# A change to a kernel

A Trainium2 kernel in raw Bass. Each change is traced through the code before it is run; then its result is given, and at the end why.

## The inputs

From the reference program:

~~~python
D_MODEL = 1024
BATCH = 1
SEQ = 1024
DEPTH = 1
N_MIXERS = 2
N_META = 16
CHUNK = 64
FRONT_PAD = CHUNK - N_META
MLSTM_HEADS = 4
MLSTM_DQK = 128
MLSTM_DV = 256
GLA_HEADS = 4
GLA_DK = 128
GLA_DV = 256
GLA_GATE_RANK = 16
GLA_TAU = 16.0
N_GROUPS = 4
EXPERTS_PER_GROUP = 8
N_EXPERTS = N_GROUPS * EXPERTS_PER_GROUP
TOP_K = 2
D_EXPERT = 512
MOE_BLOCK = 128
DEEPNORM_ALPHA = (2.0 * DEPTH) ** 0.25
DEEPNORM_BETA = (8.0 * DEPTH) ** -0.25
LN_EPS = 1e-5
NEG = -1e30
kernel_name = "hybrid_mlstm_gla_hier_moe_deepnorm"
~~~

The reference program's inputs, by name, type and shape:

~~~text
x: float32 [1, 1024, 1024]
meta_tokens: float32 [16, 1024]
l0_w_in: float32 [1024, 3080]
l0_b_gates: float32 [8]
l0_head_norm_w: float32 [1024]
l0_w_out: float32 [1024, 1024]
l0_ln1_g: float32 [1024]
l0_ln1_b: float32 [1024]
l0_w_group: float32 [1024, 4]
l0_b_group: float32 [4]
l0_w_router: float32 [1024, 32]
l0_b_router: float32 [32]
l0_w_gate: float32 [32, 1024, 512]
l0_w_up: float32 [32, 1024, 512]
l0_w_down: float32 [32, 512, 1024]
l0_ln2_g: float32 [1024]
l0_ln2_b: float32 [1024]
l1_w_in: float32 [1024, 3088]
l1_w_gate_up: float32 [16, 512]
l1_b_gate: float32 [512]
l1_head_norm_w: float32 [1024]
l1_w_out: float32 [1024, 1024]
l1_ln1_g: float32 [1024]
l1_ln1_b: float32 [1024]
l1_w_group: float32 [1024, 4]
l1_b_group: float32 [4]
l1_w_router: float32 [1024, 32]
l1_b_router: float32 [32]
l1_w_gate: float32 [32, 1024, 512]
l1_w_up: float32 [32, 1024, 512]
l1_w_down: float32 [32, 512, 1024]
l1_ln2_g: float32 [1024]
l1_ln2_b: float32 [1024]
~~~

## The kernel

This version passes the check below. Parts that the changes do not touch are left out, as marked.

~~~python
import concourse.bass as bass
from concourse import mybir
F32 = mybir.dt.float32
F32R = mybir.dt.float32r
BF16 = mybir.dt.bfloat16
I32 = mybir.dt.int32
U32 = mybir.dt.uint32
ALU = mybir.AluOpType
ACT = mybir.ActivationFunctionType
AX = mybir.AxisListType.X
P = 128
D = 1024
KC = D // P
NMETA = 16
T = 1024
NT = T // P
# ... lines 17 to 20 left out
DV = 256
QSCALE = DQ ** -0.5
ALPHA = 2.0 ** 0.25
EPS = 1e-5
NEG = -1e30
GROUPS = 4
PER_GROUP = 8
NE = 32
# ... lines 29 to 33 left out
ITEMS = NE + EXTRA
# ... lines 35 to 37 left out
K_TILES = ((0, 3), (3, 6), (6, 8))
# ... lines 39 to 53 left out
def build(nc, hcat, w_in, b_gates, head_norm_w, w_out, ln1_g, ln1_b, w_group, b_group, w_router,
# ... lines 55 to 60 left out
    ys = nc.dram_tensor("expert_rows", (2 * T, D), F32).ap()
# ... lines 62 to 64 left out
    offsets = {}
    def at(name, shape, dt=F32):
        n = 1
        for s in shape[1:]:
            n *= s
        t = nc.alloc_sbuf_tensor_at(name, list(shape), dt, offset=cursor[0])
        offsets[name] = cursor[0]
        cursor[0] += (n * (2 if dt == BF16 else 4) + 31) // 32 * 32
        assert cursor[0] <= nc.sbuf_usable_end, (name, cursor[0])
        return t
    ident = at("ident", [P, P])
    identb = at("identb", [P, P], BF16)
    maskb = at("maskb", [P, P], BF16)
# ... lines 78 to 84 stand in the diff
    hnw = at("hnw", [P, KC])
    wg_raw = at("wg_raw", [P, KC, 2 * H])
# ... lines 87 to 106 left out
    lst = at("lst", [P, 2, 6])
# ... lines 108 to 111 left out
    r_iota = at("r_iota", [P, P])
# ... lines 113 to 119 left out
    wts = at("wts", [P, NT, 2])
    fsum = at("fsum", [P, NT, 2])
    fneg = at("fneg", [P, NT])
    fsq = at("fsq", [P, NT])
    fvar = at("fvar", [P, NT])
    frs = at("frs", [P, NT])
    ftmp = at("ftmp", [P, NT])
# ... lines 127 to 157 left out
    vext = [at(f"vext{i}", [P, H, DV + 1]) for i in range(2)]
# ... lines 159 to 171 left out
    r_kn = at("r_kn", [P, 4, NT, 2])
    r_eq = at("r_eq", [P, NT, 2, EXTRA], BF16)
    def over(t, name, shape, dt=F32):
        return nc.alloc_sbuf_tensor_at(name, list(shape), dt, offset=offsets[t])
# ... lines 176 to 188 left out
    xg = [at(f"xg{i}", [P, D]) for i in range(2)]
# ... lines 190 to 195 left out
    yt = [at(f"yt{i}", [P, D]) for i in range(2)]
    tix = [at(f"tix{i}", [P, 1], I32) for i in range(2)]
    dix = [at(f"dix{i}", [P, 1], I32) for i in range(2)]
# ... lines 199 to 218 left out
    r_g4 = at("r_g4", [P, NT, GROUPS])
    r_s = at("r_s", [P, 4, NT])
    cursor[0] = offsets["qsT"]
# ... lines 222 to 225 left out
    assert cursor[0] <= offsets["r_kn"]
    cursor[0] = offsets["qsT"]
    r_ohrx = at("r_ohrx", [P, NT, 2, P], BF16)
    cursor[0] = offsets["qsT"]
    r_pr = at("r_pr", [P, NT, 2, NE], BF16)
    r_c8 = at("r_c8", [P, NT, 2, 8])
    assert cursor[0] <= offsets["r_kn"]
    hh = [over(("raw1", "whi0")[n // 4], f"hh{n}", [P, 4, D])[:, n % 4, :] for n in range(NT)]
# ... lines 234 to 242 stand in the diff
    N_BANK = (4, 5)
    U_BANK = (6, 7)
    Z_BANK = (0, 1, 4, 5)
    LIST_COLS = slice(0, NE)
    RANK_COLS = slice(64, 64 + NE)
    COUNT_COLS = slice(128, 128 + NE)
    CC_COLS = slice(384, 384 + NL)
# ... lines 250 to 259 left out
    e_lo = [sem(f"e_lo{k}") for k in range(3)]
# ... lines 261 to 267 left out
    tix_ready = [sem(f"tix_ready{s}") for s in range(2)]
    dix_ready = [sem(f"dix_ready{s}") for s in range(2)]
    scattered = [sem(f"scattered{s}") for s in range(2)]
    rows_landed = [sem(f"rows_landed{n}") for n in range(NT)]
    names = """wg_in small_in xm_landed ln1_in consts xT_mm x_hi x_lo wg_hi wg_lo wo_hi wo_lo grow_mm grow_cp
        gtok_mm g_cols g_logs b_mm aT_mm m_rows mb_mm g_arg gate_exp
        wi_arg wi_exp cm_split wi_split cm_in wi_in hi_done lo_done unit_mm unit_cp
        v_mm v_cp ones_ready kx_mm ks_done ksm_done e_mm ew_done s_mm sw_done b_row_mm qs_done n_mm num_done
        u_mm c_done rs_done nn_done gated_done ot_mm o_hi o_lo y_mm z_done h1_done h1_scale h1_mm ht_mm ht_cp lg_mm lg_done
# ... lines 277 to 283 stand in the diff
    down_w = w_down.rearrange("e (p k) n -> e p (k n)", k=FC)
# ... lines 285 to 300 left out
    def _(sp):
# ... lines 302 to 348 left out
        def load_expert(j, e, k, parts=range(2)):
            src = (gate_w, up_w, down_w)[k]
            for p in parts:
                wait(sp, e_lo[k], j * 2 + (p - 1))
                half = src[e, :, halves(p)] if isinstance(e, int) else src[bass.ds(e, 1), :, halves(p)].rearrange("e p n -> p (e n)")
# ... lines 354 to 362 left out
        sp.dma_start(wgr[:, :, 0:GROUPS], w_group.rearrange("(p k) n -> p k n", k=KC)).then_inc(N["ln1_in"], 16)
# ... lines 364 to 369 stand in the diff
            sp.wait_ge(stored[s], units_stored(s, UNITS - 1))
# ... lines 371 to 374 left out
        for c in range(2, NT):
            load_qk(c)
            load_o(c)
            if c == 5:
                sp.wait_ge(N["cc_out"], 16)
                sp.dma_start(cgb[:].rearrange("p a n -> p (a n)"), cc_dram.rearrange("(o a) n -> o (a n)", o=1).to_broadcast([P, 2 * NL])).then_inc(N["cc_in"], 16)
# ... lines 381 to 401 left out
        pairs_m1 = sp.value_load(npm1[0:1, 0:1], min_val=NE // 2 - 1, max_val=ITEMS // 2 - 1)
        def expert_of(j):
            return sp.value_load(eidx[0:1, bass.ds(j, 1)], min_val=0, max_val=NE - 1)
        with sp.Fori(3, pairs_m1) as i:
# ... lines 406 to 411 left out
        j = pairs_m1 * 2 + 1
# ... lines 413 to 415 left out
        sp.wait_ge(N["g_mm"], pairs_m1 * 4 + 4)
        sp.dma_start(g2, vec(ln2_g, P)).then_inc(N["ln2_in"], 16)
# ... lines 418 to 431 stand in the diff
            sp.wait_ge(N["f_out"], n + 1)
            sp.dma_start(out[n * P:(n + 1) * P, :], yy[n][:, 0, :]).then_inc(N["out_stored"], 16)
        for q in range(2):
            sp.wait_ge(N["f_out"], NT + q)
            c = slice(q * 512, (q + 1) * 512)
            sp.dma_start(out[T - P:T, c], yy[NT - 1][:, 0, c]).then_inc(N["out_stored"], 16)
        sp.wait_ge(N["out_stored"], 16 * (NT + 1))
    @block.gpsimd
    def _(pool):
        g = nc.gpsimd
        g.memset(ident[:], 0.0)
# ... lines 443 to 450 left out
        g.affine_select(out=ident[:], in_=ident[:], compare_op=ALU.not_equal, fill=1.0, base=0, pattern=[[-1, P]], channel_multiplier=1).then_inc(N["consts"], 1)
# ... lines 452 to 455 left out
        g.affine_select(out=selpos[:], in_=selpos[:], compare_op=ALU.not_equal, fill=1.0, base=0, pattern=[[-1, H], [0, P]], channel_multiplier=1)
# ... lines 457 to 463 stand in the diff
        g.iota(r_thr[:].bitcast(I32), [[P, 8]], base=P, channel_multiplier=0)
        pool.drain()
        g.tensor_copy(r_iota[:], r_iota[:].bitcast(I32))
        g.tensor_copy(r_val0[:], r_val0[:].bitcast(I32))
        g.tensor_copy(r_val1[:], r_val1[:].bitcast(I32))
        g.tensor_copy(r_thr[:], r_thr[:].bitcast(I32)).then_inc(N["consts"], 1)
        def store(u):
# ... lines 471 to 475 left out
            else:
                t0, t1 = ((0, 4), (4, 8))[a] if kind == "q" else K_TILES[a]
                dst = qk_rows[t0:t1, 0 if kind == "q" else 1, :, b, :].rearrange("n d t -> d n t")
                pool.dma_start(dst, stage[s][:, 0:(t1 - t0) * P].rearrange("d (n t) -> d n t", t=P)).then_inc(stored[s], 16)
# ... lines 480 to 483 left out
        pool.wait_ge(N["lo_done"], lo_count(4))
        g.memset(wgr[:, :, GROUPS:GPAD], 0.0)
# ... lines 486 to 497 stand in the diff
                g.tensor_copy(rows, tokrow[:, bass.ds(j, 1)]).then_inc(tix_ready[b], 2)
                pool.wait_ge(N["xgT_mm"], (j - 1) * 2)
                pool.wait_ge(tix_ready[b], j - b + 2)
                pool.sem_inc(N["pool_passed"], 1)
            g.indirect_dma_start(xg[b][:], None, h1_dram[0:T, :], bass.IndirectOffsetOnAxis(rows.bitcast(U32), 0),
                                 bounds_check=last_token, oob_is_err=False).then_inc(gathered[b], 16)
        def scatter(j, b):
            jj = slice(j, j + 1) if isinstance(j, int) else bass.ds(j, 1)
            wait(pool, scattered[b], (j - b) * 8)
            g.tensor_copy(dix[b][:], dstrow[:, jj]).then_inc(dix_ready[b], 2)
            wait(pool, N["y_cp"], j * 2 + 2)
            wait(pool, dix_ready[b], j - b + 2)
            pool.sem_inc(N["pool_passed"], 1)
            g.indirect_dma_start(ys[0:2 * T, :], bass.IndirectOffsetOnAxis(dix[b][:].bitcast(U32), 0), yt[b][:], None,
# ... lines 512 to 523 stand in the diff
        pool.wait_ge(N["routed_n"], 1)
        pool.wait_ge(N["routed_x"], 1)
        pairs_m2 = pool.value_load(npm1[0:1, 2:3], min_val=NE // 2 - 2, max_val=ITEMS // 2 - 2)
        with pool.Fori(STATIC // 2, pairs_m2) as i:
            for b in range(2):
                scatter(i * 2 + b, b)
                gather(i * 2 + (4 + b), b)
        for j in range(4):
            scatter(pairs_m2 * 2 + j, j % 2)
    @block.scalar
    def _(act):
        a = nc.scalar
        def hi_count_part(g, part):
            act.wait_ge(raw_landed[g % 2], 16 * (g // 2 + g % 2))
            c = halves(part)
            a.activation(whi[g % 2][:, c], raw[g % 2][:, c], ACT.Copy).then_inc(N["hi_done"], 1)
# ... lines 540 to 542 left out
        def hi_first(part):
            act.wait_ge(first_landed[part], 16)
            c = slice(part * 1024, (part + 1) * 1024)
            a.activation(whi[0][:, c], raw[0][:, c], ACT.Copy).then_inc(N["hi_done"], 1)
        def wo_hi(q, ks_):
            act.wait_ge(out_landed[q], 16)
            act.wait_ge(N["v_mm"], len(VU) - 1 + q)
            for k in ks_:
                c = slice(k * 512, (k + 1) * 512)
                a.activation(whi[q][:, c], raw_out[q][:, c], ACT.Copy, scale=hnw[:, k:k + 1]).then_inc(N["wo_hi"], 1)
        def x_hi(n):
            for q in (2 * n, 2 * n + 1):
                half = q % 2
                act.wait_ge(N["xT_mm"], q + 1)
                a.activation(xhi[:, 4 * half:4 * half + 4, tile_cols(n)], ps[4 + q % 4][:].rearrange("p (k t) -> p k t", k=4), ACT.Copy).then_inc(N["x_hi"], 1)
        def x_hi_meta():
            act.wait_ge(N["xT_mm"], 2 * NT + 1)
            a.activation(xhl[:, :, 0:NMETA], ps[4][:, 0:KC * NMETA].rearrange("p (k t) -> p k t", k=KC), ACT.Copy)
            a.activation(xhi[:, :, 0:NMETA], ps[4][:, 0:KC * NMETA].rearrange("p (k t) -> p k t", k=KC), ACT.Copy).then_inc(N["x_hi"], 1)
        def evac(u):
# ... lines 563 to 568 left out
            elif kind == "q":
                a.activation(stage[s][:], ps[s][:], ACT.Copy, scale=QSCALE).then_inc(N["unit_cp"], 1)
            else:
# ... lines 572 to 575 left out
                a.activation(stage[s][:, 0:w - m0], ps[s][:, m0:w], ACT.Copy).then_inc(N["unit_cp"], 1)
# ... lines 577 to 581 left out
        a.activation(wg16[:, :, 0:2 * H], wg_raw[:], ACT.Copy).then_inc(N["wg_hi"], 1)
# ... lines 583 to 590 left out
        for u in range(NT, UNITS):
# ... lines 592 to 594 left out
            if u == Q0 - 1:
                act.wait_ge(N["g_cols"], 1)
                a.activation(gtmp[:], glf[:], ACT.Exp, scale=-1.0).then_inc(N["g_logs"], 1)
# ... lines 598 to 603 left out
            if u == K0 + 2:
                act.wait_ge(N["wi_arg"], 1)
                a.activation(wi[:], wi[:], ACT.Exp).then_inc(N["wi_exp"], 1)
            if u == K0 + 4:
                act.wait_ge(N["g_arg"], 1)
                a.activation(gexp[:], garg[:], ACT.Exp)
                a.activation(wprev[:], warg[:], ACT.Exp).then_inc(N["gate_exp"], 1)
        hi(5)
        def v_evac(i):
            m, q = VU[i]
            act.wait_ge(N["v_mm"], i + 1)
            if m == NT:
                act.wait_ge(N["cm_in"], 48)
                act.wait_ge(N["wi_in"], 48)
                a.activation(vext[1][0:2 * NMETA, 2 * q:2 * q + 2, 0:DV], ps[V_BANK[q]][0:2 * NMETA, :].rearrange("p (h d) -> p h d", h=2), ACT.Copy).then_inc(N["v_cp"], 1)
            else:
                wait(act, N["u_mm"], 4 * m if m else 0)
                a.activation(vext[m % 2][:, 2 * q:2 * q + 2, 0:DV], ps[V_BANK[q]][:].rearrange("p (h d) -> p h d", h=2), ACT.Copy).then_inc(N["v_cp"], 1)
# ... lines 622 to 632 left out
        def gated_hi(c):
            for q in range(2):
                act.wait_ge(N["ot_mm"], 2 * c + q + 1)
                a.activation(xhi[:, 4 * q:4 * q + 4, tile_cols(c)], ps[U_BANK[q]][:].rearrange("p (k t) -> p k t", k=4), ACT.Copy).then_inc(N["o_hi"], 1)
        def copies(c):
            wait(act, N["gated_done"], c)
            for h in range(H):
                act.wait_ge(N["n_mm"], 4 * c + h + 1)
                a.activation(num[:, h, :], ps[N_BANK[h % 2]][:, 0:DV + 1], ACT.Copy).then_inc(N["num_done"], 1)
        def logit_constants():
            act.wait_ge(N["cc_mm"], 1)
            a.activation(ccs[:], ps[N_BANK[0]][0:2, CC_COLS], ACT.Copy).then_inc(N["cc_cp"], 1)
# ... lines 645 to 677 left out
        def z_T(i):
            for q in range(2):
# ... lines 680 to 683 left out
                a.activation(h1T[:, 4 * q:4 * q + 4, :], ps[U_BANK[q]][:].rearrange("p (k t) -> p k t", k=4), ACT.Copy).then_inc(N["ht_cp"], 1)
        def hi_expert(j, k, p):
            wait(act, ex_landed[k][p], j * 16 + 16)
            if k == 0:
                wait(act, N["g_mm"], j * 2 + (p - 1))
# ... lines 689 to 692 left out
            a.activation(whi[k][:, halves(p)], raw_e[k][:, halves(p)], ACT.Copy).then_inc(e_hi[k], 1)
        def xg_hi(j, b):
            for q in range(2):
                wait(act, N["xgT_mm"], j * 2 + (q + 1))
                if q == 0:
                    wait(act, N["u2_mm"], j * 2 - 2)
                a.activation(xghi[b][:, 4 * q:4 * q + 4, :].rearrange("p k t -> p (k t)"), ps[q][:], ACT.Copy).then_inc(N["xg_hi"], 1)
        def silu(j):
            wait(act, N["g_mm"], j * 2 + 2)
            wait(act, N["gu_done"], j)
            a.activation(sg[:], ps[2][:], ACT.Silu).then_inc(N["silu_done"], 1)
        def hidden_hi(j):
            wait(act, N["guT_mm"], j + 1)
            wait(act, N["y2_mm"], j * 3)
            a.activation(ghi[:].rearrange("p k t -> p (k t)"), ps[4][:], ACT.Copy).then_inc(N["g_hi"], 1)
        def y_out(j, b, q):
            if q == 0:
                wait(act, scattered[b], (j - b) * 8)
            wait(act, N["y2_mm"], j * 3 + (1 + 2 * q))
            a.activation(yt[b][:, q * 512:(q + 1) * 512], ps[5 + q][:], ACT.Copy).then_inc(N["y_cp"], 1)
# ... lines 713 to 719 left out
        for q in range(2):
            act.wait_ge(N["h1_mm"], q + 1)
            a.activation(z1[1][:, q * 512:(q + 1) * 512], ps[Z_BANK[2 + q]][:], ACT.Copy).then_inc(N["h1_done"], 1)
        act.wait_ge(N["h1_done"], NT + 1)
        act.dma_start(h1_dram[T - P:T, :], z1[1][:]).then_inc(h1_stored[1], 16)
# ... lines 725 to 730 stand in the diff
        hi_expert(1, 0, 0)
        xg_hi(1, 1)
        hi_expert(1, 0, 1)
# ... lines 734 to 752 stand in the diff
                silu(j + 1)
            if ahead == 2:
                hi_expert(j + 2, 0, 1)
# ... lines 756 to 762 stand in the diff
            if ahead:
# ... lines 764 to 767 left out
        pairs_m1 = act.value_load(npm1[0:1, 0:1], min_val=NE // 2 - 1, max_val=ITEMS // 2 - 1)
        with act.Fori(3, pairs_m1) as i:
            item(i * 2, 0)
# ... lines 771 to 796 stand in the diff
        tt, ts, stt = v.tensor_tensor, v.tensor_scalar, v.scalar_tensor_tensor
        def rsqrt(y, x, tmp):
            ts(x, x, EPS, None, ALU.add)
            dve.drain()
            newton_rsqrt(y, x, tmp)
        def newton_rsqrt(y, x, tmp):
            ts(y.bitcast(I32), x.bitcast(I32), -0.5, float(0x5F3759DF), ALU.mult, ALU.add)
            dve.drain()
            for _ in range(3):
                tt(tmp, y, y, ALU.mult)
                dve.drain()
                stt(tmp, tmp, -0.5, x, ALU.mult, ALU.mult)
                dve.drain()
                stt(y, tmp, 1.5, y, ALU.add, ALU.mult)
                dve.drain()
# ... lines 812 to 831 left out
        def wo_lo(q, ks_):
            for k in ks_:
                dve.wait_ge(N["wo_hi"], KC * q + k + 1)
                c = slice(k * 512, (k + 1) * 512)
                stt(wlo[q][:, c], raw_out[q][:, c], hnw[:, k:k + 1], whi[q][:, c].bitcast(F32), ALU.mult, ALU.subtract).then_inc(N["wo_lo"], 1)
        def x_lo(n):
            for q in (2 * n, 2 * n + 1):
                half = q % 2
                dve.wait_ge(N["x_hi"], q + 1)
                cols = (slice(None), slice(4 * half, 4 * half + 4), tile_cols(n))
                tt(xlo[cols], ps[4 + q % 4][:].rearrange("p (k t) -> p k t", k=4), xhi[cols].bitcast(F32), ALU.subtract).then_inc(N["x_lo"], 1)
# ... lines 843 to 870 left out
        stt(glf[:], gts[:, :, H:2 * H], -1.0, gts[:, :, H:2 * H], ALU.mult, ALU.max).then_inc(N["g_cols"], 1)
        lo(2)
        dve.wait_ge(N["g_logs"], 1)
        ts(gtmp[:], gtmp[:], 1.0, None, ALU.add).then_inc(N["g_cols"], 1)
        dve.wait_ge(N["g_logs"], 2)
        stt(glf[:], gts[:, :, H:2 * H], 0.0, gtmp[:], ALU.min, ALU.subtract).then_inc(N["g_cols"], 1)
# ... lines 877 to 898 left out
        tt(wi[:].rearrange("p (n t) -> p n t", t=P), mcar[:, 1:NG].unsqueeze(2).to_broadcast([H, NT, P]), cm[:, 1:, :], ALU.subtract).then_inc(N["wi_arg"], 1)
# ... lines 900 to 930 left out
        tt(ks[0:2 * NMETA], ps[F_BANK[0]][0:2 * NMETA, :].rearrange("p (h d) -> p h d", h=H), gtmp[0:2 * NMETA, 0, :].unsqueeze(2).to_broadcast([2 * NMETA, H, DQ]), ALU.mult).then_inc(N["ksm_done"], 1)
        dve.wait_ge(N["cm_in"], 48)
        for h in range(H):
            dve.wait_ge(N["u_mm"], h + 1)
            v.tensor_copy(cst[:, h, 0:DV], ps[U_BANK[h % 2]][:, 0:DV])
            ts(cst[:, h, DV:DV + 1], ps[U_BANK[h % 2]][:, DV:DV + 1], 0.5, None, ALU.mult).then_inc(N["c_done"], 1)
# ... lines 937 to 940 left out
        def scale_k(c):
            dve.wait_ge(N["kx_mm"], c + 2)
            dve.wait_ge(N["u_mm"], 4 * c + 4)
            tt(ks[:], ps[F_BANK[0]][:].rearrange("p (h d) -> p h d", h=H), gexp[:, 1, 1 + c, :].unsqueeze(2).to_broadcast([P, H, DQ]), ALU.mult).then_inc(N["ks_done"], 1)
# ... lines 945 to 948 left out
        def head_norm(c):
# ... lines 950 to 963 left out
            mean = bmv[:, :, 0:1].rearrange("p h o -> p (h o)")
# ... lines 965 to 975 left out
        def gated_lo(c):
            for q in range(2):
                dve.wait_ge(N["o_hi"], 2 * c + q + 1)
                cols = (slice(None), slice(4 * q, 4 * q + 4), tile_cols(c))
# ... lines 980 to 986 left out
        def residual(i, q):
# ... lines 988 to 993 left out
            stt(z1[i % 2][:, s], hres[i % 2][:, s], ALPHA, ps[Z_BANK[(2 * i + q) % 4]][:], ALU.mult, ALU.add).then_inc(N["z_done"], 1)
# ... lines 995 to 1016 left out
        def shift(i):
            b = i % 2
            stt(h1t[b][:], h1t[b][:], lmv[:, b, 2:3], b1[:], ALU.mult, ALU.add).then_inc(N["h1_done"], 1)
# ... lines 1020 to 1025 left out
        def logit_terms():
            dve.wait_ge(N["cc_in"], 16)
            dve.wait_ge(N["ln1_in"], 16 * 8)
            dve.wait_ge(N["ones_ready"], 1)
            dve.wait_ge(N["n_mm"], 4 * NT)
            dve.wait_ge(N["consts"], 3)
# ... lines 1032 to 1036 left out
        def choice(i):
            b, row = i % 2, lg[:, i, :]
            dve.wait_ge(N["lg_mm"], i + 1)
            stt(row, cgb[:, 0, :], lmv[:, b, 0:1], ps[F_BANK[0]][:, 0:NL], ALU.mult, ALU.add).then_inc(N["lg_done"], 1)
# ... lines 1041 to 1058 left out
            tt(r_a[:, i, :], r_oh[:, i, 0, :], r_oh[:, i, 1, :], ALU.add).then_inc(N["r_hot"], 1)
# ... lines 1060 to 1071 left out
        def slots(i):
# ... lines 1073 to 1077 left out
            tt(r_ohr[i % 2][:], iota_s, r_rank[:, i, :].unsqueeze(2).to_broadcast([P, 2, P]), ALU.is_equal).then_inc(N["r_slot"], 1)
# ... lines 1079 to 1103 left out
        def item_list():
# ... lines 1105 to 1112 left out
            ts(npm1[:, 2:3], npm1[:, 0:1], -1.0, None, ALU.add).then_inc(N["routed_n"], 1)
# ... lines 1114 to 1123 left out
        def past_128_items():
# ... lines 1125 to 1127 left out
            tt(base, base, over_c, ALU.add)
            dve.drain()
            stt(item_x, over_c, 1.0, base, ALU.min, ALU.mult)
            dve.drain()
            tt(r_eq[:].rearrange("p n k j -> p (n k) j"), r_iota[:, 1:EXTRA + 1].unsqueeze(1).to_broadcast([P, 2 * NT, EXTRA]),
               item_x.unsqueeze(2).to_broadcast([P, 2 * NT, EXTRA]), ALU.is_equal)
        def past_128_values():
            dve.drain()
            tt(r_rhsx[0], r_eq[:], r_val0[:].unsqueeze(1).unsqueeze(3).to_broadcast([P, NT, 2, EXTRA]), ALU.mult)
            tt(r_rhsx[1], r_eq[:], r_val1[:].unsqueeze(2).unsqueeze(3).to_broadcast([P, NT, 2, EXTRA]), ALU.mult)
        def past_128_slots(half):
            slot = pairs(r_kn[:, 2])
            m = slice(half * NT, half * NT + NT)
            tt(r_ohrx[:].rearrange("p n k s -> p (n k) s")[:, m, :], r_iota[:].unsqueeze(1).to_broadcast([P, NT, P]), slot[:, m].unsqueeze(2).to_broadcast([P, NT, P]), ALU.is_equal).then_inc(N["rx_done"], 1)
        def rows_past_128():
            dve.wait_ge(N["rx_mm"], 1)
# ... lines 1144 to 1152 stand in the diff
            dve.drain()
            tt(r_s[:, 2, :], r_s[:, 2, :], r_s[:, 3, :], ALU.mult)
            dve.drain()
# ... lines 1156 to 1169 stand in the diff
            weigh(c)
            if c < NT - 1:
# ... lines 1172 to 1228 left out
        ts(inverse_diag[:], ident[:], lmv[:, 1, 2:3], None, ALU.mult).then_inc(N["h1_scale"], 1)
        choice(NT - 1)
        marks(NT - 1)
        def lo_expert(j, k, p):
            wait(dve, e_hi[k], j * 2 + (p + 1))
            tt(wlo[k][:, halves(p)], raw_e[k][:, halves(p)], whi[k][:, halves(p)].bitcast(F32), ALU.subtract).then_inc(e_lo[k], 1)
        slots(NT - 1)
        so_far(NT - 1)
        dve.drain()
# ... lines 1238 to 1243 stand in the diff
                s = slice(4 * q, 4 * q + 4)
                tt(xglo[b][:, s, :].rearrange("p k t -> p (k t)"), ps[q][:], xghi[b][:, s, :].rearrange("p k t -> p (k t)").bitcast(F32), ALU.subtract).then_inc(N["xg_lo"], 1)
# ... lines 1246 to 1250 left out
            wait(dve, N["g_hi"], j + 1)
            tt(glo[:].rearrange("p k t -> p (k t)"), ps[4][:], ghi[:].rearrange("p k t -> p (k t)").bitcast(F32), ALU.subtract).then_inc(N["g_lo"], 1)
# ... lines 1253 to 1258 stand in the diff
            lo_expert(0, 2, p)
        lo_expert(1, 0, 0)
        xg_lo(1, 1)
        lo_expert(1, 0, 1)
        def item(j, b, ahead=2):
            times_up(j)
            if ahead:
# ... lines 1266 to 1273 stand in the diff
                lo_expert(j + 1, 1, 1)
# ... lines 1275 to 1303 left out
        pairs_m1 = dve.value_load(npm1[0:1, 0:1], min_val=NE // 2 - 1, max_val=ITEMS // 2 - 1)
        with dve.Fori(6, pairs_m1) as i:
            item(i * 2, 0)
            item(i * 2 + 1, 1)
# ... lines 1308 to 1361 stand in the diff
    def _(pe):
# ... lines 1363 to 1369 left out
        def x_T(n):
            pe.wait_ge(xt_landed[n % 2], 16 * (n // 2 + 1))
            xv = xt[n % 2][:].rearrange("p (m k) -> p k m", k=KC)
            for half in range(2):
                q = 2 * n + half
                wait(pe, N["x_lo"], q - 3)
                for k in range(4):
                    last = t.transpose(ps[4 + q % 4][:, k * P:(k + 1) * P], xv[:, 4 * half + k, :], ident[:])
# ... lines 1378 to 1439 left out
        def logit_constants():
            pe.wait_ge(N["ln1_in"], 16 * 8)
            pe.wait_ge(N["ones_ready"], 1)
# ... lines 1443 to 1449 left out
        pe.wait_ge(N["consts"], 1)
# ... lines 1451 to 1465 left out
        pe.wait_ge(N["consts"], 2)
# ... lines 1467 to 1701 left out
        pe.wait_ge(N["counted"], 1)
        t.matmul(ps[U_BANK[1]][:, COUNT_COLS], onesb[:], r_acum[:, NT, :], start=True, stop=True).then_inc(N["cnt_mm"], 1)
        def rows_T(j, b):
# ... lines 1705 to 1707 left out
            for q in range(2):
                for k in range(4):
                    last = t.transpose(ps[q][:, k * P:(k + 1) * P], xv[:, 4 * q + k, :], ident[:])
                last.then_inc(N["xgT_mm"], 1)
        def up_or_gate(j, b, k, bank, done, chunks=range(KC)):
            wh = whi[k][:].rearrange("p (k n) -> p k n", k=KC)
            wl = wlo[k][:].rearrange("p (k n) -> p k n", k=KC)
            for kk in chunks:
                if kk % 4 == 0:
                    wait(pe, e_lo[k], j * 2 + (kk // 4 + 1))
                last = mm3(ps[bank][:], xghi[b][:, kk, :], xglo[b][:, kk, :], wh[:, kk, :], wl[:, kk, :], kk == 0, kk == KC - 1)
                if kk % 4 == 3:
                    last.then_inc(done, 1)
# ... lines 1721 to 1740 left out
        def down(j):
            wait(pe, N["g_lo"], j + 1)
            wait(pe, N["y_cp"], j * 2)
            wh = whi[2][:].rearrange("p (k n) -> p k n", k=FC)
            wl = wlo[2][:].rearrange("p (k n) -> p k n", k=FC)
            for q in range(2):
                c = slice(q * 512, (q + 1) * 512)
                for k in range(FC):
                    if q == 0 and k % 2 == 0:
                        wait(pe, e_lo[2], j * 2 + (k // 2 + 1))
# ... lines 1751 to 1770 left out
        pe.wait_ge(e_lo[0], 1)
        awake(U_BANK[0], 8)
        pe.wait_ge(e_lo[0], 2)
# ... lines 1774 to 1781 left out
        pairs_m1 = pe.value_load(npm1[0:1, 0:1], min_val=NE // 2 - 1, max_val=ITEMS // 2 - 1)
        with pe.Fori(6, pairs_m1) as i:
            item(i * 2, 0)
            item(i * 2 + 1, 1)
        item(pairs_m1 * 2, 0, ahead=1)
# ... lines 1787 to 1815 stand in the diff
        "b_router", "w_gate", "w_up", "w_down", "ln2_g", "ln2_b"]
def kernel(x, meta_tokens, **params):
# ... lines 1818 to 1822 left out
    rows = np.concatenate([np.asarray(meta_tokens), x[0]])
    arrays = {"hcat": rows}
    args = [nc.dram_tensor("hcat", rows.shape, F32, kind="ExternalInput").ap()]
# ... lines 1826 to 1828 left out
    out = nc.dram_tensor("out", (T, D), F32, kind="ExternalOutput").ap()
# ... lines 1830 to 1832 left out
~~~

## The check

Each version is built for the chip and then run in the instruction-level simulator with its race detector on. The run must end, and the outputs must be finite and agree with the reference within bounds. A version can fail by a data race, a semaphore race, a deadlock, NaN or inf, wrong values, a read of memory that it has not written, or a refusal by the build. The simulator fills memory that was never written with NaN and refuses most reads of bytes that still belong to an earlier tile.

## Change 1, to the kernel above

~~~diff
--- before.py
+++ after.py
@@ -78,7 +78,7 @@
     upto = at("upto", [P, P])
     beforeb = at("beforeb", [P, P], BF16)
     onesb = at("onesb", [P, P], BF16)
-    ones = at("ones", [P, 2])
+    ones = at("ones", [P, 4])
     sel = at("sel", [3 * H, H, P], BF16)
     cm_rows = at("cm_rows", [3 * H, NT, P], BF16)
     wi_rows = at("wi_rows", [3 * H, NT, P], BF16)
@@ -234,9 +234,18 @@
     yy = [over(("raw_up", "raw_down", "whi1", "wlo1")[n // 2], f"yy{n}", [P, 2, 2, D])[:, n % 2] for n in range(NT)]
     ln2_gb = over("wlo0", "ln2_gb", [P, 2, D])
     g2, b2 = ln2_gb[:, 0, :], ln2_gb[:, 1, :]
-    diags = nc.alloc_sbuf_tensor_at("diags", [P, 11, P], F32, offset=offsets["wlo0"] + 2 * D * 4)
-    BY_PE = (1, 3, 4, 6, 7)
-    SUM_BANK = {1: (0, 1), 3: (2, 3), 4: (4, 7), 6: (5, 6), 7: (0, 1)}
+    fstd = over("lst", "fstd", [P, NT])
+    BY_PE = (4, 5, 6, 7)
+    diags = nc.alloc_sbuf_tensor_at("diags", [P, 1 + 2 * len(BY_PE), P], F32, offset=offsets["wlo0"] + 2 * D * 4)
+    SUM_BANK = {4: (0, 1), 5: (2, 3), 6: (4, 7), 7: (5, 6)}
+    LAST_BANK = {0: (0, 1), 1: (2, 3), 2: (4, 7), 3: (5, 6)}
+    EARLY = 4
+    FSCALED = (1, 2, 3, 7)
+    ALPHA_READY, WEIGHT_READY = 4, {4: 6, 5: 9, 6: 11, 7: 13}
+    last_hot = over("xg0", "last_hot", [P, EARLY, P])
+    last_cols = over("xg1", "last_cols", [P, 8])
+    last_w = nc.alloc_sbuf_tensor_at("last_w", [P, 3, EARLY], F32, offset=offsets["xg1"] + 64)
+    clear = over("r_kn", "clear", [P, 256])
     ps = [nc.alloc_psum_tensor(f"bank{i}", [P, 512], F32) for i in range(8)]
     V_BANK = (0, 1)
     F_BANK = (2, 3)
@@ -277,7 +286,7 @@
         cc_mm cc_cp cc_out cc_in wg_scaled r_hot rk_mm r_slot list_mm counted cnt_mm routed routed_n
         rx_done rx_mm routed_x w_arg w_exp pool_passed
         xgT_mm xg_hi xg_lo g_mm silu_done u2_mm gu_done guT_mm g_hi g_lo y2_mm y_cp
-        ln2_in f_scaled diag_in second_landed f_mm f_sum f_mean f_sq f_out out_stored""".split()
+        ln2_in f_scaled diag_in second_landed f_mm f_cp f_mean f_sq f_out out_stored""".split()
     N = {n: sem(n) for n in names}
     gate_w = w_gate.rearrange("e (p k) n -> e p (k n)", k=KC)
     up_w = w_up.rearrange("e (p k) n -> e p (k n)", k=KC)
@@ -364,6 +373,8 @@
         sp.dma_start(wgr[:, :, GPAD:], w_router.rearrange("(p k) n -> p k n", k=KC)).then_inc(N["ln1_in"], 16)
         sp.dma_start(bgr[:, 0:GROUPS], vec(b_group, P)).then_inc(N["ln1_in"], 16)
         sp.dma_start(bgr[:, GPAD:], vec(b_router, P)).then_inc(N["ln1_in"], 16)
+        for n in range(EARLY):
+            sp.dma_start(ys[2 * n * P:2 * (n + 1) * P, :].rearrange("(p a) (r c) -> p (a r) c", a=2, c=256), clear[:].unsqueeze(1).to_broadcast([P, 8, 256])).then_inc(rows_landed[n], 16)
         sp.wait_ge(N["lo_done"], lo_count(5))
         sp.dma_start(raw_out[0][:].rearrange("p (k n) -> p k n", k=KC), w_out[:, 0:512].rearrange("(p k) n -> p k n", k=KC)).then_inc(out_landed[0], 16)
         for s in range(3):
@@ -418,14 +429,19 @@
         sp.dma_start(b2, vec(ln2_b, P)).then_inc(N["ln2_in"], 16)
         for n in range(NT):
             t0 = n * P
+            if n < EARLY:
+                sp.wait_ge(rows_landed[n], 16)
             sp.dma_start(hh[n], h1_dram[t0:t0 + P, :]).then_inc(rows_landed[n], 16)
-        for s in range(2):
-            sp.wait_ge(scattered[s], pairs_m1 * 16 + 16)
-        for n in range(NT):
+        sp.wait_ge(scattered[0], pairs_m1 * 16 + 16)
+        sp.wait_ge(scattered[1], pairs_m1 * 16)
+        for n in range(EARLY):
+            sp.wait_ge(e_lo[1 + n // 2], pairs_m1 * 4 + 4)
+            sp.wait_ge(rows_landed[n], 32)
+            t0 = n * P
+            sp.dma_start(yy[n].rearrange("p a d -> p (a d)"), ys[2 * t0:2 * (t0 + P), :].rearrange("(p a) d -> p (a d)", a=2)).then_inc(rows_landed[n], 16)
+        sp.wait_ge(scattered[1], pairs_m1 * 16 + 16)
+        for n in range(EARLY, NT):
             sp.wait_ge(rows_landed[n], 16)
-        for k in range(2):
-            sp.dma_start(yy[0][:, k, :], ys[0:2 * P, :].rearrange("(p a) d -> a p d", a=2)[k]).then_inc((rows_landed[0], N["second_landed"])[k], 16)
-        for n in range(1, NT):
             t0 = n * P
             sp.dma_start(yy[n].rearrange("p a d -> p (a d)"), ys[2 * t0:2 * (t0 + P), :].rearrange("(p a) d -> p (a d)", a=2)).then_inc(rows_landed[n], 16)
         for n in range(NT - 1):
@@ -457,7 +473,8 @@
         for i in range(3):
             g.affine_select(out=sel[:], in_=sel[:], compare_op=ALU.not_equal, fill=1.0, base=-H * i, pattern=[[-1, H], [0, P]], channel_multiplier=1)
             pool.drain()
-        g.memset(ones[:], 1.0).then_inc(N["consts"], 1)
+        g.memset(ones[:, 2:4], EPS)
+        g.memset(ones[:, 0:2], 1.0).then_inc(N["consts"], 1)
         g.iota(r_iota[:].bitcast(I32), [[1, P]], base=0, channel_multiplier=0)
         g.iota(r_val0[:].bitcast(I32), [[1, 2]], base=1, channel_multiplier=2)
         g.iota(r_val1[:].bitcast(I32), [[2 * P, NT]], base=0, channel_multiplier=0)
@@ -486,12 +503,16 @@
         g.memset(bgr[:, GROUPS:GPAD], NEG)
         for b in range(2):
             last = g.memset(vext[b][:, :, DV:DV + 1], 1.0)
+        g.memset(clear[:], 0.0)
         last.then_inc(N["ones_ready"], 1)
         last_token, last_row = pool.to_reg(T - 1), pool.to_reg(2 * T - 1)
         def gather(j, b):
             if isinstance(j, int):
                 rows = tokrow[:, j:j + 1]
                 wait(pool, N["xgT_mm"], (j - 1) * 2 if j > 1 else 0)
+                if j in (4, 5):
+                    g.memset(xg[b][:], 0.0).then_inc(tix_ready[b], 2)
+                    pool.wait_ge(tix_ready[b], STATIC + 4)
             else:
                 rows = tix[b][:]
                 pool.wait_ge(gathered[b], (j - b) * 8)
@@ -512,12 +533,14 @@
                                  bounds_check=last_row, oob_is_err=False).then_inc(scattered[b], 16)
         STATIC = 12
         for s in range(2):
-            pool.sem_inc(tix_ready[s], STATIC + 4)
+            pool.sem_inc(tix_ready[s], STATIC + 2)
         for s in range(2):
             pool.wait_ge(h1_stored[s], 16 * (NT // 2))
         pool.wait_ge(N["routed"], 1)
         for j in range(4):
             gather(j, j % 2)
+        for n in range(EARLY):
+            pool.wait_ge(rows_landed[n], 16)
         for j in range(STATIC):
             scatter(j, j % 2)
             gather(4 + j, j % 2)
@@ -725,6 +748,9 @@
         for p in range(2):
             hi_expert(0, 1, p)
         hi_expert(0, 2, 0)
+        act.wait_ge(N["w_arg"], 1)
+        a.activation(r_g4[:], r_g4[:], ACT.Exp)
+        a.activation(r_s[:, 1, :], r_s[:, 0, :], ACT.Exp).then_inc(N["w_exp"], 1)
         xg_hi(0, 0)
         a.activation(ftmp[:, 0:1], ones[:, 0:1], ACT.Silu)
         hi_expert(0, 2, 1)
@@ -734,19 +760,23 @@
         silu(0)
         def scale_rows(tiles):
             for n in tiles:
-                act.wait_ge(rows_landed[n], 16)
+                act.wait_ge(rows_landed[n], 32)
                 a.activation(hh[n], hh[n], ACT.Copy, scale=ALPHA).then_inc(N["f_scaled"], 1)
+        def weight_diagonals(tiles):
+            for n in tiles:
+                for k in range(2):
+                    a.activation(diags[:, 1 + 2 * BY_PE.index(n) + k, :], ident[:], ACT.Copy, scale=wts[:, n, k:k + 1]).then_inc(N["f_scaled"], 1)
         def item(j, b, ahead=2):
             if ahead:
                 hi_expert(j + 1, 1, 0)
                 hi_expert(j + 1, 1, 1)
             if not ahead:
-                scale_rows((0, 2))
+                scale_rows((0,))
             hidden_hi(j)
             if not ahead:
-                act.wait_ge(N["w_arg"], 1)
-                a.activation(r_g4[:], r_g4[:], ACT.Exp)
-                a.activation(r_s[:, 1, :], r_s[:, 0, :], ACT.Exp).then_inc(N["w_exp"], 1)
+                scale_rows((1, 2))
+                a.activation(diags[:, 0, :], ident[:], ACT.Copy, scale=ALPHA).then_inc(N["f_scaled"], 1)
+                weight_diagonals((4,))
             if ahead == 2:
                 hi_expert(j + 2, 0, 0)
             if ahead:
@@ -756,7 +786,7 @@
                 xg_hi(j + 2, b)
             y_out(j, b, 0)
             if not ahead:
-                scale_rows((5,))
+                scale_rows((3,))
             if ahead:
                 hi_expert(j + 1, 2, 0)
             y_out(j, b, 1)
@@ -771,26 +801,33 @@
             item(i * 2 + 1, 1)
         item(pairs_m1 * 2, 0, ahead=1)
         item(pairs_m1 * 2 + 1, 1, ahead=0)
-        def squares(n, done):
-            act.wait_ge(N["f_mean"], done)
+        def squares(n):
+            act.wait_ge(N["f_mean"], n + 1)
             a.activation(yy[n][:, 0, :], hh[n], ACT.Square, bias=fneg[:, n:n + 1], accum_out=fsq[:, n:n + 1]).then_inc(N["f_sq"], 1)
         def sums_out(n):
             for q in range(2):
-                act.wait_ge(N["f_mm"], 2 * BY_PE.index(n) + q + 1)
-                a.activation(hh[n][:, q * 512:(q + 1) * 512], ps[SUM_BANK[n][q]][:], ACT.Copy, accum_out=fsum[:, n, q:q + 1]).then_inc(N["f_sum"], 1)
-        squares(0, 1)
-        sums_out(1)
-        squares(2, 2)
-        squares(1, 3)
-        sums_out(3)
-        squares(3, 4)
-        squares(5, 5)
+                act.wait_ge(N["f_mm"], 1 + 2 * EARLY + 2 * BY_PE.index(n) + q + 1)
+                a.activation(hh[n][:, q * 512:(q + 1) * 512], ps[SUM_BANK[n][q]][:], ACT.Copy, accum_out=fsum[:, n, q:q + 1]).then_inc(N["f_cp"], 1)
+        def deviations(cols):
+            act.drain()
+            a.activation(fstd[:, cols], fsq[:, cols], ACT.Sqrt, bias=ones[:, 2:3], scale=1.0 / D).then_inc(N["f_sq"], 1)
+        weight_diagonals((5, 6, 7))
+        squares(0)
+        a.activation(fstd[:, 0:1], ones[:, 0:1], ACT.Sqrt)
+        squares(1)
+        squares(2)
         sums_out(4)
-        squares(4, 6)
+        squares(3)
+        deviations(slice(0, 4))
+        squares(4)
+        sums_out(5)
+        squares(5)
+        deviations(slice(4, 6))
         sums_out(6)
-        squares(6, 7)
+        squares(6)
         sums_out(7)
-        squares(7, 8)
+        squares(7)
+        deviations(slice(6, 8))
     @block.vector
     def _(dve):
         v = nc.vector
@@ -1144,9 +1181,10 @@
             v.memset(r_big[:], 1e6)
             dve.drain()
             token_rows(U_BANK[1], slice(0, EXTRA), NE).then_inc(N["routed_x"], 1)
-        def expert_weights():
+        def weight_arguments():
             tt(r_g4[:], lg[:, :, 0:GROUPS], r_gv[:, :, 0:1].to_broadcast([P, NT, GROUPS]), ALU.subtract)
             tt(r_s[:, 0, :], r_tv[:, :, 1], r_tv[:, :, 0], ALU.subtract).then_inc(N["w_arg"], 1)
+        def expert_weights():
             dve.wait_ge(N["w_exp"], 1)
             red(r_s[:, 2, :], r_g4[:], ALU.add)
             ts(r_s[:, 3, :], r_s[:, 1, :], 1.0, None, ALU.add)
@@ -1156,14 +1194,26 @@
             v.reciprocal(wts[:, :, 0], r_s[:, 2, :])
             dve.drain()
             tt(wts[:, :, 1], wts[:, :, 0], r_s[:, 1, :], ALU.mult)
-        def weight_diagonals(j):
-            dve.drain()
-            dve.wait_ge(N["g_mm"], j * 2 + 2)
-            ts(diags[:, 0, :], ident[:], ALPHA, None, ALU.mult)
-            for i, n in enumerate(BY_PE):
-                for k in range(2):
-                    last = ts(diags[:, 1 + 2 * i + k, :], ident[:], wts[:, n, k:k + 1], None, ALU.mult)
+        def last_tokens(j):
+            dve.wait_ge(tix_ready[1], j + 1)
+            dve.wait_ge(dix_ready[1], j + 1)
+            dve.wait_ge(N["xgT_mm"], j * 2 + 2)
+            v.tensor_copy(last_cols[:, 0:1], tix[1][:])
+            v.tensor_copy(last_cols[:, 1:2], dix[1][:])
+            dve.drain()
+            stt(last_cols[:, 3:4], last_cols[:, 0:1], -2.0, last_cols[:, 1:2], ALU.mult, ALU.add)
+            dve.drain()
+            ts(last_cols[:, 2:3], last_cols[:, 3:4], -1.0, 1.0, ALU.mult, ALU.add)
+            for n in range(EARLY):
+                last = ts(last_hot[:, n, :], r_iota[:], float(n * P), last_cols[:, 0:1], ALU.add, ALU.is_equal)
             last.then_inc(N["diag_in"], 1)
+        def last_weights():
+            dve.wait_ge(N["f_mm"], 1)
+            for k in range(2):
+                tt(last_w[:, k, :], ps[5][:, 0:2 * EARLY].rearrange("p (n k) -> p k n", k=2)[:, k, :], wts[:, 0:EARLY, k], ALU.mult)
+            dve.drain()
+            tt(last_w[:, 2, :], last_w[:, 0, :], last_w[:, 1, :], ALU.add).then_inc(N["diag_in"], 1)
+            dve.drain()
         for c in range(NT):
             if c:
                 head_norm(c - 1)
@@ -1238,6 +1288,7 @@
         dve.sem_inc(N["counted"], 1)
         dve.wait_ge(N["list_mm"], NT)
         token_rows(F_BANK[1], LIST_COLS, 0).then_inc(N["routed"], 1)
+        weight_arguments()
         def xg_lo(j, b):
             for q in range(2):
                 wait(dve, N["xg_hi"], j * 2 + (q + 1))
@@ -1253,6 +1304,7 @@
         for p in range(2):
             lo_expert(0, 0, p)
         lo_expert(0, 1, 0)
+        expert_weights()
         xg_lo(0, 0)
         lo_expert(0, 1, 1)
         for p in range(2):
@@ -1266,8 +1318,7 @@
                 lo_expert(j + 1, 1, 0)
             hidden_lo(j)
             if not ahead:
-                expert_weights()
-                weight_diagonals(j)
+                last_tokens(j)
             if isinstance(j, int) and j == 11:
                 rows_past_128()
             if ahead:
@@ -1308,54 +1359,72 @@
         item(pairs_m1 * 2, 0, ahead=1)
         item(pairs_m1 * 2 + 1, 1, ahead=0)
         def expert_sum(n):
-            dve.wait_ge(N["f_scaled"], (0, 2, 5).index(n) + 1)
-            dve.wait_ge(rows_landed[n], 32)
+            dve.wait_ge(N["f_scaled"], FSCALED[n])
+            dve.wait_ge(rows_landed[n], 48)
             stt(hh[n], yy[n][:, 0, :], wts[:, n, 0:1], hh[n], ALU.mult, ALU.add)
             dve.drain()
-            if n == 0:
-                dve.wait_ge(N["second_landed"], 16)
-            stt(hh[n], yy[n][:, 1, :], wts[:, n, 1:2], hh[n], ALU.mult, ALU.add, accum_out=fsum[:, n, 0:1])
-            dve.drain()
-            ts(fneg[:, n:n + 1], fsum[:, n, 0:1], -1.0 / D, None, ALU.mult).then_inc(N["f_mean"], 1)
+            stt(hh[n], yy[n][:, 1, :], wts[:, n, 1:2], hh[n], ALU.mult, ALU.add)
+        def mean(n):
+            ts(fneg[:, n:n + 1], fsum[:, n, 0:1], fsum[:, n, 1:2], -1.0 / D, ALU.add, ALU.mult).then_inc(N["f_mean"], 1)
+        def last_rows(n):
+            for q in range(2):
+                c = slice(q * 512, (q + 1) * 512)
+                dve.wait_ge(N["f_mm"], 1 + 2 * n + q + 1)
+                stt(hh[n][:, c], ps[LAST_BANK[n][q]][:], last_w[:, 2, n:n + 1], hh[n][:, c], ALU.mult, ALU.add, accum_out=fsum[:, n, q:q + 1])
+            dve.drain()
+            mean(n)
         def mean_by_pe(n):
-            dve.wait_ge(N["f_sum"], 2 * BY_PE.index(n) + 2)
-            ts(fneg[:, n:n + 1], fsum[:, n, 0:1], fsum[:, n, 1:2], -1.0 / D, ALU.add, ALU.mult).then_inc(N["f_mean"], 1)
+            dve.wait_ge(N["f_cp"], 2 * BY_PE.index(n) + 2)
+            mean(n)
         def centred(n):
             dve.drain()
             stt(yy[n][:, 1, :], hh[n], fneg[:, n:n + 1], g2, ALU.add, ALU.mult)
-        def spread(m):
-            cols = slice(m, m + 4)
-            dve.wait_ge(N["f_sq"], m + 4)
+        def spread(cols, counted):
+            dve.wait_ge(N["f_sq"], counted - 1)
             ts(fvar[:, cols], fsq[:, cols], 1.0 / D, EPS, ALU.mult, ALU.add)
-            dve.drain()
-            newton_rsqrt(frs[:, cols], fvar[:, cols], ftmp[:, cols])
+            dve.wait_ge(N["f_sq"], counted)
+            v.reciprocal(frs[:, cols], fstd[:, cols])
+            dve.drain()
+            tt(ftmp[:, cols], frs[:, cols], frs[:, cols], ALU.mult)
+            dve.drain()
+            stt(ftmp[:, cols], ftmp[:, cols], -0.5, fvar[:, cols], ALU.mult, ALU.mult)
+            dve.drain()
+            stt(frs[:, cols], ftmp[:, cols], 1.5, frs[:, cols], ALU.add, ALU.mult)
+            dve.drain()
         def final(n, c=slice(0, D)):
             stt(yy[n][:, 0, c], yy[n][:, 1, c], frs[:, n:n + 1], b2[:, c], ALU.mult, ALU.add).then_inc(N["f_out"], 1)
+        expert_sum(0)
+        expert_sum(1)
+        last_weights()
+        expert_sum(2)
+        last_rows(0)
         dve.wait_ge(N["ln2_in"], 32)
-        expert_sum(0)
         centred(0)
-        expert_sum(2)
-        mean_by_pe(1)
+        expert_sum(3)
+        last_rows(1)
+        centred(1)
+        last_rows(2)
         centred(2)
-        centred(1)
-        mean_by_pe(3)
+        last_rows(3)
         centred(3)
-        expert_sum(5)
-        spread(0)
+        mean_by_pe(4)
+        centred(4)
+        spread(slice(0, 4), 5)
         final(0)
         final(1)
-        mean_by_pe(4)
-        centred(4)
+        mean_by_pe(5)
         centred(5)
         final(2)
         final(3)
+        spread(slice(4, 6), 8)
+        final(4)
         mean_by_pe(6)
         centred(6)
+        final(5)
         mean_by_pe(7)
         centred(7)
-        spread(4)
-        for n in range(4, NT - 1):
-            final(n)
+        spread(slice(6, 8), 11)
+        final(6)
         for q in range(2):
             final(NT - 1, slice(q * 512, (q + 1) * 512))
     @block.tensor
@@ -1787,29 +1856,34 @@
         item(pairs_m1 * 2 + 1, 1, ahead=0)
         def residual_in(n):
             pe.wait_ge(rows_landed[n], 16)
+            pe.wait_ge(N["f_mean"], n - EARLY + 1)
             for q in range(2):
                 t.matmul(ps[SUM_BANK[n][q]][:], diags[:, 0, :], hh[n][:, q * 512:(q + 1) * 512], start=True, stop=False)
         def experts_in(n):
+            pe.wait_ge(N["f_scaled"], WEIGHT_READY[n])
             pe.wait_ge(rows_landed[n], 32)
             for q in range(2):
                 for k in range(2):
                     last = t.matmul(ps[SUM_BANK[n][q]][:], diags[:, 1 + 2 * BY_PE.index(n) + k, :], yy[n][:, k, q * 512:(q + 1) * 512], start=False, stop=k == 1)
                 last.then_inc(N["f_mm"], 1)
+        def last_in(n):
+            for q in range(2):
+                t.matmul(ps[LAST_BANK[n][q]][:], last_hot[:, n, :], yt[1][:, q * 512:(q + 1) * 512], start=True, stop=True).then_inc(N["f_mm"], 1)
         pe.wait_ge(N["diag_in"], 1)
-        residual_in(1)
-        residual_in(3)
-        pe.wait_ge(scattered[1], pairs_m1 * 16 + 16)
-        residual_in(4)
+        pe.wait_ge(N["y_cp"], pairs_m1 * 4 + 3)
+        for n in range(EARLY):
+            last = t.matmul(ps[5][:, 2 * n:2 * n + 2], last_hot[:, n, :], last_cols[:, 2:4], start=True, stop=True)
+        last.then_inc(N["f_mm"], 1)
         pe.wait_ge(N["y_cp"], pairs_m1 * 4 + 4)
-        pe.wait_ge(rows_landed[0], 32)
-        residual_in(6)
-        experts_in(1)
-        experts_in(3)
-        pe.wait_ge(N["f_sum"], 2)
-        residual_in(7)
-        experts_in(4)
-        experts_in(6)
-        experts_in(7)
+        last_in(0)
+        last_in(1)
+        last_in(2)
+        pe.wait_ge(N["diag_in"], 2)
+        last_in(3)
+        pe.wait_ge(N["f_scaled"], ALPHA_READY)
+        for n in range(EARLY, NT):
+            residual_in(n)
+            experts_in(n)
     block.__exit__(None, None, None)
     dma_ok.__exit__(None, None, None)
 _INS = ["w_in", "b_gates", "head_norm_w", "w_out", "ln1_g", "ln1_b", "w_group", "b_group", "w_router",
~~~

### Trace

1. Hunks in order.
- `ones` grows to [P, 4].
- New names: `fstd` over `lst`, `LAST_BANK`, `last_hot` over `xg0`, `last_cols` and `last_w` over `xg1`, and `clear` [P, 256] over `r_kn`; `diags` now has 9 blocks.
- `f_cp` replaces `f_sum`, and `second_landed` is no longer used.
- SP issues four DMAs from `clear` to `ys`, each adding 16 to `rows_landed[0..3]`.
- SP tail: `yy[0..3]` are read from `ys` before the last scatter is awaited.
- Pool: EPS in `ones[:, 2:4]`, a memset of `clear`, memsets of `xg` for items 4 and 5, `tix_ready` base 14 in place of 16, and waits on `rows_landed` before scatters.
- ACT: earlier weight Exp, scaling and diagonals, and Sqrt deviations.
- DVE: `weight_arguments`, `last_tokens`, `last_weights`, `last_rows`, and a new `spread`.
- PE: one-hot matmuls into banks 5, 0 to 7, then sums for tiles 4 to 7.

2. `tix_ready`: base 14. `gather(4, 0)` adds 2 and waits for `STATIC + 4` = 16, and `gather(5, 1)` does the same. The first dynamic gather, j=16, b=0, waits for 18 = 16 + 2. For the smallest last item j=31, b=1, the count is 32, and `last_tokens` waits for j+1 = 32. `dix_ready[1]` is also 32 after scatter 31. Before the memset of `xg[0]`, `xgT_mm` >= 6 means items 0 to 2 have been transposed. The counts agree.

3. `f_scaled`: tile 0 gives 1; tiles 1 and 2 give 2 and 3; the ALPHA diagonal gives 4; tile 4 gives 5 and 6; tile 3 gives 7; tiles 5, 6, 7 end at 9, 11, 13. `FSCALED = (1, 2, 3, 7)` and `WEIGHT_READY` agree.

4. `f_mm`: 1 for bank 5, then two per early tile, ending at 9, then two per late tile. `last_rows(n)` waits for 1+2n+q+1, and `sums_out(4)` waits for 10. `f_sq`: squares 0 to 3 give 4, deviations 5; squares 4 and 5 give 7, deviations 8; squares 6 and 7 give 10, deviations 11. `spread(..., 5)`, 8 and 11 agree.

5. PSUM banks: the first one-hot matmul writes bank 5 after `y_cp` >= 4·pairs_m1+3, so `y_out` q=0 has read it. `last_in(3)` overwrites bank 5 after `diag_in` 2, raised after `last_weights` has read it. `residual_in(4)` reuses banks 0 and 1 after `f_mean` 1, and tile 7 reuses 5 and 6 after `f_mean` 4. These close.

6. SBUF reuse in the tail: `last_hot` is 4·128·4 = 2048 bytes inside the 4096 of `xg0`, and `last_cols` ends before byte 64 of `xg1`. `xgT_mm` >= 2j+2 says the last transposes have read both. `yy[0..3]` lie over `raw_up` and `raw_down`, and `e_lo[1]` and `e_lo[2]` at 4·pairs_m1+4 count the last reads of those. `rows_landed[n]` goes 16, 32, 48, with SP waiting between its DMAs.

7. Who writes `clear` before SP reads it? The Pool lines are:
`last = g.memset(vext[b][:, :, DV:DV + 1], 1.0)`
`g.memset(clear[:], 0.0)`
`last.then_inc(N["ones_ready"], 1)`
`last` was bound in the loop, so it is the memset of `vext[1]`. The increment sits on that instruction, and the memset of `clear` carries none. `ones_ready` can reach 1 while `clear` is unwritten or half written.

8. What does SP wait for? Immediately before the four DMAs stand only `dma_start` lines for `wgr` and `bgr`, and after them `sp.wait_ge(N["lo_done"], lo_count(5))`. Some earlier SP lines are left out. A wait there on `ones_ready` would not cover the later memset of `clear`. The Trainium skill's GPSIMD page says that completion gates whatever waits on the instruction's own semaphore, and that consecutive Pool instructions are no barrier between the Q7 cores. So an earlier Pool instruction's completion says nothing about the `clear` memset.

9. Could a later Pool signal order it? The next ones printed are `pool.sem_inc(tix_ready[s], STATIC + 2)`, which comes from the sequencer and is not a completion of the memset. The first later engine increments on Pool are in `gather(4, 0)`, after `pool.wait_ge(rows_landed[n], 16)`. That wait needs the `clear` DMAs to have landed already. No such increment can therefore order the DMA after the memset; it would be a cycle. The write by Pool and the four reads by SP's DMA are unordered on every schedule. If the DMA goes first it reads old or unwritten bytes of `r_kn` and its neighbours; if it goes after, the pair is still unordered.

10. Second place: the early reads of `ys`. SP waits for `scattered[0]` >= 16·pairs_m1+16 and `scattered[1]` >= 16·pairs_m1, that is, all but the last item. Pool's last `scatter` waits only for its buffer, `y_cp` and `dix_ready`, and then writes `ys[0:2T]`. Nothing orders it against the reads of `ys` rows 0 to 1023. If the last item holds a token below 512, its row is in race. A row landed before the read would also be counted twice, since `last_in` adds `yt[1]` again. Whether the last item holds such a token depends on the routing, so this fault is possible, not certain.

11. EPS and Exp: `ones[:, 2:4]` is written just before the memset that raises `consts` and carries no increment, but ACT's first use of it as a bias is in the tail, behind later Pool engine increments such as `tix_ready`, seen through the gathers. `weight_arguments` raises `w_arg` before ACT's Exp, and `expert_weights` waits for `w_exp`. ACT reaches that Exp after `hi_expert(0, 2, 0)`, whose data does not depend on `expert_weights`. No cycle shows.

12. Weighing: the missing completion signal on the `clear` memset comes first in time and holds on every schedule. The unordered last scatter comes much later and depends on data. An unwritten read would be the other face of the first fault if the DMA wins. Since the memset is short and the DMA has start latency, a race report between Pool's write and SP's DMA read is the likelier first failure. The forecast is a data race on `clear`.

Verdict before the run: it fails with a data race (chance of passing: 8 in 100).

### Result

The version read memory that it had not written, or went out of bounds.

~~~text
RuntimeError: Attempt to read data for sbuf tensor clear_226 (id: 183) accessed memory that's uninitialized
~~~

## Trying a fix

Steps 7 to 9 found this: `clear_226` is the tile whose memset raises nothing, and SP's DMA read it unwritten. SP needs a completion signal of that memset, so `ones_ready` moves onto it. Step 10's unordered last scatter and the rewriting of `r_kn` under `clear` get waits too.

~~~diff
--- before.py
+++ after.py
@@ -374,4 +374,5 @@
         sp.dma_start(bgr[:, 0:GROUPS], vec(b_group, P)).then_inc(N["ln1_in"], 16)
         sp.dma_start(bgr[:, GPAD:], vec(b_router, P)).then_inc(N["ln1_in"], 16)
+        sp.wait_ge(N["ones_ready"], 1)
         for n in range(EARLY):
             sp.dma_start(ys[2 * n * P:2 * (n + 1) * P, :].rearrange("(p a) (r c) -> p (a r) c", a=2, c=256), clear[:].unsqueeze(1).to_broadcast([P, 8, 256])).then_inc(rows_landed[n], 16)
@@ -504,5 +505,5 @@
         for b in range(2):
             last = g.memset(vext[b][:, :, DV:DV + 1], 1.0)
-        g.memset(clear[:], 0.0)
+        last = g.memset(clear[:], 0.0)
         last.then_inc(N["ones_ready"], 1)
         last_token, last_row = pool.to_reg(T - 1), pool.to_reg(2 * T - 1)
@@ -523,9 +524,11 @@
             g.indirect_dma_start(xg[b][:], None, h1_dram[0:T, :], bass.IndirectOffsetOnAxis(rows.bitcast(U32), 0),
                                  bounds_check=last_token, oob_is_err=False).then_inc(gathered[b], 16)
-        def scatter(j, b):
+        def scatter(j, b, read_first=()):
             jj = slice(j, j + 1) if isinstance(j, int) else bass.ds(j, 1)
             wait(pool, scattered[b], (j - b) * 8)
             g.tensor_copy(dix[b][:], dstrow[:, jj]).then_inc(dix_ready[b], 2)
             wait(pool, N["y_cp"], j * 2 + 2)
+            for n in read_first:
+                pool.wait_ge(rows_landed[n], 48)
             wait(pool, dix_ready[b], j - b + 2)
             pool.sem_inc(N["pool_passed"], 1)
@@ -553,5 +556,5 @@
                 gather(i * 2 + (4 + b), b)
         for j in range(4):
-            scatter(pairs_m2 * 2 + j, j % 2)
+            scatter(pairs_m2 * 2 + j, j % 2, range(EARLY if j == 3 else 0))
     @block.scalar
     def _(act):
@@ -1160,4 +1163,6 @@
             red(pairs(r_kn[:, 1]), r_pr[:].rearrange("p n k e -> p (n k) e"), ALU.add)
         def past_128_items():
+            for n in range(EARLY):
+                dve.wait_ge(rows_landed[n], 16)
             rank, over_c, base, slot, item_x = pairs(r_rank[:]), pairs(r_kn[:, 0]), pairs(r_kn[:, 1]), pairs(r_kn[:, 2]), pairs(r_kn[:, 3])
             dve.drain()
~~~

`ones_ready` still counts to 1, now after `clear` is written. SP's new wait stands before its wait for `lo_count(5)`, while Pool needs `lo_count(4)`, so a cycle is unlikely. The last scatter follows the early reads at 48, which need no part of it, and `dix_ready` still rises beforehand. Left-out lines may share the bytes that `clear` covers beyond `r_kn`, or those of the moved weight tiles; that is the main remaining risk. Chance of passing: 66 in 100.

The patched version passed the check.

The run confirms that the patched order passes the check; it was not run on a chip. The patch cures the fault and gives up the last scatter's overlap with the early reads of `ys`. No run tested the waits on 48 and in `past_128_items` alone. The latter stands before printed writes of `r_kn`, such as `tt(base, base, over_c, ALU.add)`, and before the write of `r_eq`, which lies behind `r_kn` yet under `clear`. It does not stand before `red(pairs(r_kn[:, 1])` in the lines above that function, which writes `r_kn` too. The calls are not printed, so whether that wait was needed, and what orders the `red` after SP's reads of `clear`, rests on left-out lines.

## Why change 1 failed

The rule comes from the architecture page of the Trainium skill: engines run in parallel and only semaphores order them. Before the change neither the tile nor the four DMAs existed, and `ones_ready` on the last `vext` memset covered all that its waiters needed.

A chip would be harmed too when the DMA wins. Old SBUF bytes would go to `ys`. Rows that an earlier scatter fills are overwritten, but the last item's rows below token 512 are read early, and `expert_sum` would add their garbage to the sum made from `last_in`. On the chip this was not run.

The trace in hindsight. Steps 7 to 9 found the cause. One detail of step 9 is false: the first later increment on a printed Pool compute instruction is not in `gather(4, 0)` but in `scatter(0, 0)`, whose `g.tensor_copy(dix[b][:], dstrow[:, jj]).then_inc(dix_ready[b], 2)` runs before it. That line also stands after the waits on `rows_landed[n]`, so the step's conclusion holds.

Step 12 went wrong in choosing the symptom: "Since the memset is short and the DMA has start latency". It compared durations and never asked when each queue reaches its instruction. Pool reaches the memset only after its stores of all the units, while SP issues its DMAs before its own `sp.wait_ge(stored[s], units_stored(s, UNITS - 1))`, with only loads just before. A late writer and an early reader in fresh memory make an uninitialized read the likelier report.

Step 10's second fault is real where the last item holds a token below 512; no run shows it by itself. The patched version orders the two: its last scatter waits until `rows_landed[n]` reaches 48 for every early tile, so the early reads cannot take in a row that `last_in` adds again.

To carry over. When a buffer gets a new initialising memset, check that the increment hangs on that very instruction, or on a later one that cannot complete before it, and that every reader on another queue is ordered after that increment, by a wait of its own or through a chain of waits; for a DMA, the wait belongs on the engine that issues it. To tell a race from an uninitialized read, compare the waits standing before writer and reader, not their durations.
